# A change to a kernel

A Trainium2 kernel in Tile for eight cores. Each change is traced through the code before it is run; then its result is given, and at the end why.

## The inputs

From the reference program:

~~~python
D_MODEL = 1024
BATCH = 1
SEQ = 2048
DEPTH = 1
GRID_W = 64
D_MIX = 1024
EPS = 1e-6
HG_HEADS = 4
HG_DK = 128
HG_DV = 128
HG_KW = HG_HEADS * HG_DK
HG_VW = HG_HEADS * HG_DV
CHUNK = 64
ATT_HEADS = 8
ATT_KV_HEADS = 2
ATT_DH = 64
ATT_GROUP = ATT_HEADS // ATT_KV_HEADS
ATT_QW = ATT_HEADS * ATT_DH
ATT_KVW = ATT_KV_HEADS * ATT_DH
ROPE_THETA = 10000.0
Q_BLOCK = 128
D_IN = 2 * HG_KW + HG_KW + 2 * HG_VW + ATT_QW + 2 * ATT_KVW
D_FF = -(-8 * D_MODEL // (3 * 256)) * 256
kernel_name = "hybrid_hgrn2_axial_gqa_encoder"
_drawn_inputs = setup_float32
def setup_float32(seed: int = 0) -> dict:
    key = jax.random.key(0)
    ks = jax.random.split(key, 16)
    f32 = jnp.float32
    gain = lambda k, shape: 1.0 + 0.02 * jax.random.normal(k, shape, f32)
    return {
        "x": jax.random.normal(ks[0], (BATCH, SEQ, D_MODEL), f32),
        "norm1_w": gain(ks[1], (DEPTH, D_MODEL)),
        "w_in": jax.random.normal(ks[2], (DEPTH, D_MODEL, D_IN), f32) * D_MODEL ** -0.5,
        "lb_logits": 0.5 * jax.random.normal(ks[3], (2, DEPTH + 1, HG_KW), f32),
        "hg_norm_w": gain(ks[4], (DEPTH, HG_DV)),
        "q_norm_w": gain(ks[5], (DEPTH, ATT_DH)),
        "k_norm_w": gain(ks[6], (DEPTH, ATT_DH)),
        "att_norm_w": gain(ks[7], (DEPTH, ATT_QW)),
        "w_out": jax.random.normal(ks[8], (DEPTH, D_MIX, D_MODEL), f32) * D_MIX ** -0.5,
        "norm2_w": gain(ks[9], (DEPTH, D_MODEL)),
        "w_gate_up": jax.random.normal(ks[10], (DEPTH, D_MODEL, 2 * D_FF), f32) * D_MODEL ** -0.5,
        "w_down": jax.random.normal(ks[11], (DEPTH, D_FF, D_MODEL), f32) * D_FF ** -0.5,
        "final_norm_w": gain(ks[12], (D_MODEL,)),
    }
def setup_float32(seed=0):
    import zlib
    import numpy as np
    out = dict(_drawn_inputs(seed))
    spreads = {}
    factors = {'lb_logits': 3.491,
     'hg_norm_w': 7.853,
     'q_norm_w': 4.456,
     'k_norm_w': 4.398,
     'att_norm_w': 4.717,
     'norm2_w': 4.733,
     'final_norm_w': 2.893}
    for name, (base, spread) in spreads.items():
        noise = np.random.default_rng([zlib.crc32(name.encode()), seed]).standard_normal(out[name].shape)
        drawn = base * np.exp(spread * noise) if base else spread * noise
        out[name] = jnp.asarray(drawn.astype(out[name].dtype))
    for name, factor in factors.items():
        out[name] = (out[name] * factor).astype(out[name].dtype)
    return out
def setup_inputs():
    return {k: jnp.asarray(v).astype(jnp.bfloat16) for k, v in setup_float32(0).items()}
~~~

## The kernel

This version passes the check below.

~~~python
import numpy as np
import concourse.bass as bass
from concourse import mybir
from concourse.kernels.custom_comms.mesh import tile_mesh_allgather_device, tile_mesh_alltoall_device
ACT = mybir.ActivationFunctionType
ALU = mybir.AluOpType
AX = mybir.AxisListType
F32 = mybir.dt.float32
BF = mybir.dt.bfloat16
U8 = mybir.dt.uint8
GROUPS = [list(range(8))]
ROW = ("core_a", "core_b", "hbm")
EPS = 1e-6
def input_shard_spec():
    return {"x": (None, ROW, None)}
def _rope_table():
    t = np.arange(2048)
    freqs = 10000.0 ** (-np.arange(0, 32, 2, dtype=np.float32) / np.float32(32))
    row = (t // 64).astype(np.float32)
    col = (t % 64).astype(np.float32)
    ang = np.concatenate([row[:, None] * freqs, col[:, None] * freqs], axis=-1).astype(np.float32)
    return np.concatenate([np.cos(ang), np.sin(ang)], axis=-1).astype(np.float32)
def _masks():
    s = np.arange(128)[:, None]
    t = np.arange(128)[None, :]
    return np.concatenate([s <= t, s >= t], axis=1).astype(np.uint8)
def kernel(tc, ins, outs):
    nc = tc.nc
    out = outs[0][0]
    x_in = ins["x"][0]
    w_in = ins["w_in"][0].rearrange("(k p) c -> p k c", p=128)
    w_out = ins["w_out"][0].rearrange("(k p) c -> p k c", p=128)
    w_gu = ins["w_gate_up"][0].rearrange("(k p) c -> p k c", p=128)
    w_dn = ins["w_down"][0].rearrange("(k p) c -> p k c", p=128)
    rope_dram = nc.inline_tensor(_rope_table(), name="rope_tab")
    mask_dram = nc.inline_tensor(_masks(), name="mask_tab")
    ident_dram = nc.inline_tensor(np.eye(128, dtype=np.float32).astype(mybir.dt.np(BF)) if hasattr(mybir.dt, "np") else _bf_eye(), name="ident_tab")
    pid = nc.sync.partition_id()
    V, S, G, T, D = nc.vector, nc.scalar, nc.gpsimd, nc.tensor, nc.sync
    def bc(ap, shape):
        return ap.to_broadcast(shape)
    from contextlib import ExitStack
    with ExitStack() as st:
        P = st.enter_context(tc.sbuf_pool(name="persist", bufs=1))
        W = st.enter_context(tc.sbuf_pool(name="wts", bufs=1))
        R = st.enter_context(tc.sbuf_pool(name="rot", bufs=2))
        PS = st.enter_context(tc.psum_pool(name="ps", bufs=2))
        eps_t = P.tile([128, 1], F32, name="eps_t")
        V.memset(eps_t[:], EPS)
        warm = P.tile([128, 1], F32, name="warm")
        S.activation(warm[:], eps_t[:], ACT.Tanh)
        x_sb = P.tile([128, 2, 1024], BF, name="x_sb")
        for t in range(2):
            D.dma_start(out=x_sb[:, t, :], in_=x_in[t * 128:(t + 1) * 128, :])
        n1b = P.tile([128, 1024], BF, name="n1b", tag="bw", bufs=1)
        D.dma_start(out=n1b[:], in_=ins["norm1_w"][0].partition_broadcast(128))
        ident = P.tile([128, 128], BF, name="ident")
        D.dma_start(out=ident[:], in_=ident_dram[:, :])
        prow = P.tile([64, 128], BF, name="prow")
        G.memset(prow[:], 0.0)
        S.dma_start(out=prow[0:8, :], in_=ins["norm1_w"][0].rearrange("(k p) -> k p", p=128))
        S.dma_start(out=prow[8:12, :], in_=ins["att_norm_w"][0].rearrange("(k p) -> k p", p=128))
        S.dma_start(out=prow[12:13, :], in_=ins["hg_norm_w"][:, :])
        S.dma_start(out=prow[13:21, :], in_=ins["lb_logits"][0].rearrange("l (h p) -> (l h) p", p=128))
        S.dma_start(out=prow[21:29, :], in_=ins["lb_logits"][1].rearrange("l (h p) -> (l h) p", p=128))
        D1 = dict(tag="u8", bufs=11)
        D2 = dict(tag="d2", bufs=11)
        S.dma_start(out=prow[29:37, :], in_=ins["norm2_w"][0].rearrange("(k p) -> k p", p=128))
        wkv = W.tile([128, 8, 256], BF, name="wkv", **D2)
        D.dma_start(out=wkv[:], in_=w_in[:, :, 3072:3328])
        rope = P.tile([128, 2, 64], F32, name="rope")
        D.dma_start(out=rope[:], in_=rope_dram[bass.ds(pid * 256, 256), :].rearrange("(t p) c -> p t c", p=128))
        qkw = P.tile([128, 2, 64], BF, name="qkw")
        S.dma_start(out=qkw[:, 0, :], in_=ins["q_norm_w"][0].partition_broadcast(128))
        S.dma_start(out=qkw[:, 1, :], in_=ins["k_norm_w"][0].partition_broadcast(128))
        wsec = {}
        def load_sec(name, c0):
            w = W.tile([128, 8, 512], BF, name="w_" + name, **D1)
            D.dma_start(out=w[:], in_=w_in[:, :, c0:c0 + 512])
            wsec[name] = w
        load_sec("ff", 512)
        load_sec("fb", 1024)
        load_sec("uq", 0)
        mask = P.tile([128, 2, 128], U8, name="mask")
        D.dma_start(out=mask[:], in_=mask_dram[:, :].rearrange("p (d t) -> p d t", d=2))
        load_sec("ug", 2048)
        load_sec("aq", 2560)
        load_sec("ui", 1536)
        vr = W.tile([128, 2, 1024], BF, name="vr", **D2)
        vi = vr[:, 0, :].rearrange("p (t f) -> p t f", t=2)
        rmask = vr[:, 1, :]
        mS = W.tile([128, 2, 2, 4, 128], BF, name="mS", **D2)
        ones = P.tile([128, 128], BF, name="ones")
        G.memset(ones[:], 1.0)
        nhalf = P.tile([128, 16], F32, name="nhalf")
        G.memset(nhalf[:], -0.5)
        G.memset(mS[:], 0.0)
        G.memset(rmask, 1.0)
        G.memset(rmask.rearrange("p (c t) -> p c t", t=64)[:, :, 0:1], 0.0)
        pT_ps = PS.tile([128, 64], BF, name="pT_ps", tag="mm")
        T.transpose(pT_ps[:, 0:64], prow[0:64, :], ident[0:64, 0:64])
        pT = P.tile([128, 37], F32, name="pT")
        V.tensor_copy(out=pT[:], in_=pT_ps[:, 0:37])
        n2w = pT[:, 29:37]
        n1w = pT[:, 0:8]
        attw = pT[:, 8:12]
        hgw_half = P.tile([128, 1], F32, name="hgw_half")
        V.tensor_scalar(out=hgw_half[:], in0=pT[:, 12:13], scalar1=0.5, scalar2=None, op0=ALU.mult)
        lbv = pT[:, 13:29].rearrange("p (d l h) -> p d l h", d=2, l=2)
        lth = P.tile([128, 2, 4], F32, name="lth")
        V.tensor_tensor(out=lth[:], in0=lbv[:, :, 0, :], in1=lbv[:, :, 1, :], op=ALU.subtract)
        S.activation(lth[:], lth[:], ACT.Tanh, scale=0.5)
        Ac = P.tile([128, 2, 4], F32, name="Ac")
        Bc = P.tile([128, 2, 4], F32, name="Bc")
        nAc = P.tile([128, 2, 4], F32, name="nAc")
        V.tensor_scalar(out=Ac[:], in0=lth[:], scalar1=-0.25, scalar2=0.25, op0=ALU.mult, op1=ALU.add)
        V.tensor_scalar(out=Bc[:], in0=lth[:], scalar1=0.25, scalar2=0.75, op0=ALU.mult, op1=ALU.add)
        V.tensor_scalar(out=nAc[:], in0=lth[:], scalar1=0.25, scalar2=-0.25, op0=ALU.mult, op1=ALU.add)
        def rstd_of(dst, ss, n, inv):
            G.tensor_scalar(out=dst, in0=ss, scalar1=inv, scalar2=EPS, op0=ALU.mult, op1=ALU.add)
            G.tensor_tensor(out=dst, in0=dst, in1=nhalf[:, 0:n], op=ALU.pow)
        hT = W.tile([128, 8, 256], BF, name="hT", **D2)
        for t in range(2):
            h = R.tile([128, 1024], BF, name="h", tag="hrow")
            ss = R.tile([128, 1], F32, name="ss1", tag="ss1")
            S.activation(h[:], x_sb[:, t, :], ACT.Square, accum_out=ss[:])
            rs = R.tile([128, 1], F32, name="rs1", tag="rs1")
            rstd_of(rs[:], ss[:], 1, 1.0 / 1024)
            V.scalar_tensor_tensor(out=h[:], in0=x_sb[:, t, :], scalar=rs[:], in1=n1b[:], op0=ALU.mult, op1=ALU.mult)
            hp = PS.tile([128, 8, 128], BF, name="hp", tag="mm")
            for k in range(8):
                T.transpose(hp[:, k, :], h[:, k * 128:(k + 1) * 128], ident[:])
            V.tensor_copy(out=hT[:, 0:4, t * 128:(t + 1) * 128], in_=hp[:, 0:4])
            S.copy(out=hT[:, 4:8, t * 128:(t + 1) * 128], in_=hp[:, 4:8])
        rt = P.tile([128, 2, 2, 4, 32], F32, name="rt")
        for qk in range(2):
            wv = qkw[:, qk, :].rearrange("p (j e) -> p j e", e=2)
            for t in range(2):
                for kind, (cs, e) in enumerate([(0, 0), (1, 1), (1, 0), (0, 1)]):
                    sc = 0.125 if qk == 0 else 1.0
                    V.scalar_tensor_tensor(out=rt[:, t, qk, kind, :], in0=rope[:, t, cs * 32:cs * 32 + 32], scalar=sc,
                                           in1=wv[:, :, e], op0=ALU.mult, op1=ALU.mult)
        def rope_norm(ps_ap, nh, t, qk, dst_view):
            sqx = W.tile([128, 2, 8, 64], F32, name="sqx", **D2)
            sq = sqx[:, 0]
            S.activation(sq[:, 0:nh, :], ps_ap, ACT.Square)
            ssq = R.tile([128, 8], F32, name="ssq", tag="ssq")
            V.tensor_reduce(out=ssq[:, 0:nh], in_=sq[:, 0:nh, :], op=ALU.add, axis=AX.X)
            rq = R.tile([128, 8], F32, name="rq", tag="rq")
            rstd_of(rq[:, 0:nh], ssq[:, 0:nh], nh, 1.0 / 64)
            xn = sqx[:, 1]
            V.tensor_tensor(out=xn[:, 0:nh, :], in0=ps_ap, in1=bc(rq[:, 0:nh].unsqueeze(2), [128, nh, 64]), op=ALU.mult)
            xv = xn[:, 0:nh, :].rearrange("p h (j e) -> p h j e", e=2)
            tmp = W.tile([128, 4, 8, 32], F32, name="ropetmp", **D2)
            for kind, e in enumerate([0, 1, 0, 1]):
                eng = V if kind < 2 else G
                eng.tensor_tensor(out=tmp[:, kind, 0:nh, :], in0=xv[:, :, :, e],
                                  in1=bc(rt[:, t, qk, kind, :].unsqueeze(1), [128, nh, 32]), op=ALU.mult)
            V.tensor_tensor(out=dst_view[:, :, 0:32], in0=tmp[:, 0, 0:nh, :], in1=tmp[:, 1, 0:nh, :], op=ALU.subtract)
            G.tensor_tensor(out=dst_view[:, :, 32:64], in0=tmp[:, 2, 0:nh, :], in1=tmp[:, 3, 0:nh, :], op=ALU.add)
        kvp = P.tile([128, 772], BF, name="kvp")
        KV = P.tile([128, 8, 772], BF, name="KV")
        vview = kvp[:, 512:772].rearrange("p (t v d) -> p t v d", t=2, v=2)
        G.memset(vview[:, :, :, 64:65], 1.0)
        kv_ps = []
        for t in range(2):
            ps = PS.tile([128, 512], F32, name="kv_ps", tag="pv")
            for k in range(8):
                T.matmul(ps[:, 0:256], lhsT=hT[:, k, t * 128:(t + 1) * 128], rhs=wkv[:, k, :], start=(k == 0), stop=(k == 7))
            kv_ps.append(ps)
        for t in range(2):
            ps = kv_ps[t]
            S.copy(out=vview[:, t, :, 0:64], in_=ps[:, 128:256].rearrange("p (v d) -> p v d", v=2))
            kn = R.tile([128, 2, 64], F32, name="kn", tag="kn", bufs=1)
            rope_norm(ps[:, 0:128].rearrange("p (v d) -> p v d", v=2), 2, t, 1, kn[:])
            kz = R.tile([128, 2, 128], BF, name="kz", tag="kz")
            kT_ps = PS.tile([128, 2, 128], BF, name="kT_ps", tag="mm")
            for v in range(2):
                hi, lo = (slice(0, 64), slice(64, 128)) if v == 0 else (slice(64, 128), slice(0, 64))
                V.tensor_copy(out=kz[:, v, hi], in_=kn[:, v, :])
                V.tensor_tensor(out=kz[:, v, lo], in0=kn[:, v, :], in1=kz[:, v, hi], op=ALU.subtract)
                G.memset(kz[:, v, lo.start:lo.start + 1], 1.0)
                T.transpose(kT_ps[:, v, :], kz[:, v, :], ident[:])
            V.tensor_copy(out=kvp[:, 0:512].rearrange("p (v c) -> p v c", v=2)[:, :, t * 128:(t + 1) * 128], in_=kT_ps[:])
        tile_mesh_allgather_device(tc, KV[:], kvp[:], "R p f -> S p R f", replica_groups=GROUPS)
        def proj_T(name, use):
            for hh in range(2):
                ps = PS.tile([128, 2, 256], F32, name="pT_" + name, tag="st", bufs=4)
                for i in range(2):
                    h = hh * 2 + i
                    for k in range(8):
                        T.matmul(ps[:, i, :], lhsT=wsec[name][:, k, h * 128:(h + 1) * 128], rhs=hT[:, k, :],
                                 start=(k == 0), stop=(k == 7))
                use(slice(hh * 512, hh * 512 + 512), ps[:].rearrange("p h t -> p (h t)"))
        tg = W.tile([128, 2, 1024], F32, name="tg", **D1)
        gg = W.tile([128, 2, 1032], F32, name="gg", **D1)
        bb = W.tile([128, 2, 1024], F32, name="bb", **D1)
        EE = W.tile([128, 4, 1024], BF, name="EE", **D1)
        qk3 = W.tile([128, 4, 1024], BF, name="qk3", **D1)
        sv_all = EE[:].bitcast(F32).rearrange("p a f -> p (a f)").rearrange("p (a f) -> p a f", a=2)
        last = []
        G.memset(gg[:, :, 0:8], 0.0)
        def silu_of(idx):
            def use(cs, ps):
                sv = sv_all[:, idx // 3, cs]
                last.append(S.activation(sv, ps, ACT.Tanh, scale=0.5))
                V.scalar_tensor_tensor(out=qk3[:, idx, cs], in0=sv, scalar=1.0, in1=ps, op0=ALU.add, op1=ALU.mult)
            return use
        for d, name in ((0, "ff"), (1, "fb")):
            proj_T(name, lambda cs, ps: S.activation(tg[:, d, cs], ps, ACT.Tanh, scale=0.5))
        proj_T("uq", silu_of(0))
        proj_T("ug", silu_of(3))
        q_ps = []
        for t in range(2):
            ps = PS.tile([128, 512], F32, name="q_ps", tag="pv")
            for k in range(8):
                T.matmul(ps[:], lhsT=hT[:, k, t * 128:(t + 1) * 128], rhs=wsec["aq"][:, k, :], start=(k == 0), stop=(k == 7))
            q_ps.append(ps)
        for t in range(2):
            ps = PS.tile([128, 512], F32, name="i_ps", tag="mm")
            for k in range(8):
                T.matmul(ps[:], lhsT=hT[:, k, t * 128:(t + 1) * 128], rhs=wsec["ui"][:, k, :], start=(k == 0), stop=(k == 7))
            S.copy(out=vi[:, t, :], in_=ps[:])
        qz = {}
        for t in range(2):
            ps = q_ps[t]
            qn = W.tile([128, 8, 2, 64], BF, name="qn", **D2)
            rope_norm(ps[:].rearrange("p (h d) -> p h d", d=64), 8, t, 0, qn[:, :, 0, :])
            G.tensor_copy(out=qn[:, :, 1, :], in_=qn[:, :, 0, :])
            G.memset(qn[:, 0:4, 1, 0:1], 0.0)
            G.memset(qn[:, 4:8, 0, 0:1], 0.0)
            for v in range(2):
                qT_ps = PS.tile([128, 4, 128], BF, name="qT_ps", tag="mm")
                for g in range(4):
                    T.transpose(qT_ps[:, g, :], qn[:, v * 4 + g, :, :].rearrange("p v d -> p (v d)"), ident[:])
                z = P.tile([128, 4, 128], BF, name=f"qz{t}{v}")
                S.copy(out=z[:], in_=qT_ps[:])
                qz[t, v] = z
        qin = W.tile([128, 2, 1024], BF, name="qin", **D2)
        kin = W.tile([128, 2, 1024], BF, name="kin", **D2)
        qx = W.tile([128, 2, 1024], BF, name="qx", **D2)
        kE = W.tile([128, 2, 1024], BF, name="kE", **D2)
        pq = W.tile([128, 2, 2, 512], BF, name="pq", **D2)
        with tc.issue_after(last[-1].ins):
            pre = S.preload_act_table_set("natural_log_exp_and_others")
        for d in range(2):
            for h in range(4):
                hs = slice(h * 256, (h + 1) * 256)
                with tc.issue_after(pre.ins):
                    S.activation(gg[:, d, 8 + h * 256:8 + (h + 1) * 256], tg[:, d, hs], ACT.Ln,
                                 bias=Bc[:, d, h:h + 1], scale=Ac[:, d, h:h + 1])
                G.tensor_scalar(out=qk3[:, 1 + d, hs], in0=tg[:, d, hs], scalar1=nAc[:, d, h:h + 1],
                                scalar2=Ac[:, d, h:h + 1], op0=ALU.mult, op1=ALU.add)
        V.tensor_tensor_scan(out=bb[:, 0, :], data0=rmask, data1=gg[:, 0, 8:1032], initial=0.0, op0=ALU.mult, op1=ALU.add)
        V.tensor_tensor_scan(out=bb[:, 1, :], data0=gg[:, 1, 7:1031], data1=rmask, initial=0.0, op0=ALU.add, op1=ALU.mult)
        b4 = bb[:].rearrange("p d (h c t) -> p d h c t", h=4, c=4)
        g4 = gg[:, 1, 8:1032].rearrange("p (h c t) -> p h c t", h=4, c=4)
        ref = P.tile([128, 2, 4, 4], F32, name="ref")
        tot = P.tile([128, 2, 4, 4], F32, name="tot")
        dif = P.tile([128, 2, 4, 4], F32, name="dif")
        V.tensor_copy(out=ref[:, 0], in_=b4[:, 0, :, :, 31])
        V.tensor_copy(out=tot[:, 0], in_=b4[:, 0, :, :, 63])
        V.tensor_copy(out=ref[:, 1], in_=b4[:, 1, :, :, 32])
        V.tensor_tensor(out=tot[:, 1], in0=b4[:, 1, :, :, 63], in1=g4[:, :, :, 63], op=ALU.add)
        for d in range(2):
            bv = bb[:, d, :].rearrange("p (hc t) -> p hc t", t=64)
            V.tensor_tensor(out=bv, in0=bv, in1=bc(ref[:, d].rearrange("p h c -> p (h c)").unsqueeze(2), [128, 16, 64]),
                            op=ALU.subtract)
            S.activation(EE[:, 2 * d + 1, :], bb[:, d, :], ACT.Exp, scale=(-1.0 if d == 0 else 1.0))
        V.tensor_tensor(out=dif[:], in0=tot[:], in1=ref[:], op=ALU.subtract)
        sca = P.tile([128, 2, 2, 4, 4], F32, name="sca")
        scb = P.tile([128, 2, 4, 6], F32, name="scb")
        V.memset(scb[:], 0.0)
        pairs = P.tile([128, 2, 4, 2], F32, name="pairs")
        for d in range(2):
            fi, se, t2 = d, 1 - d, 1 - d
            lr = (dif if d == 0 else ref)[:, d].rearrange("p h (t i) -> p h t i", i=2)
            br = (ref if d == 0 else dif)[:, d].rearrange("p h (t i) -> p h t i", i=2)
            to = tot[:, d].rearrange("p h (t i) -> p h t i", i=2)
            kEl = sca[:, 0, d].rearrange("p h (t i) -> p h t i", i=2)
            qxl = sca[:, 1, d].rearrange("p h (t i) -> p h t i", i=2)
            V.tensor_tensor(out=kEl[:, :, :, fi], in0=lr[:, :, :, fi], in1=to[:, :, :, se], op=ALU.add)
            V.tensor_copy(out=kEl[:, :, :, se], in_=lr[:, :, :, se])
            V.tensor_tensor(out=pairs[:, d], in0=lr[:, :, :, fi], in1=br[:, :, :, se], op=ALU.add)
            V.tensor_copy(out=qxl[:, :, :, fi], in_=br[:, :, :, fi])
            V.tensor_tensor(out=qxl[:, :, :, se], in0=br[:, :, :, se], in1=to[:, :, :, fi], op=ALU.add)
            V.tensor_copy(out=scb[:, d, :, 2:4], in_=qxl[:, :, t2, :])
            V.tensor_reduce(out=scb[:, d, :, 4:5], in_=to[:, :, t2, :], op=ALU.add, axis=AX.X)
            V.tensor_reduce(out=scb[:, d, :, 5:6], in_=to[:, :, 1 - t2, :], op=ALU.add, axis=AX.X)
            V.tensor_tensor(out=qxl[:, :, t2, :], in0=qxl[:, :, t2, :], in1=bc(scb[:, d, :, 5:6], [128, 4, 2]), op=ALU.add)
            V.tensor_tensor(out=scb[:, d, :, 5:6], in0=scb[:, d, :, 4:5], in1=scb[:, d, :, 5:6], op=ALU.add)
        S.activation(sca[:], sca[:], ACT.Exp)
        S.activation(scb[:], scb[:], ACT.Exp)
        S.activation(pairs[:], pairs[:], ACT.Exp)
        def ck(ap):
            return ap.rearrange("p (hc t) -> p hc t", t=64)
        def per_chunk(ap):
            return bc(ap.rearrange("p h c -> p (h c)").unsqueeze(2), [128, 16, 64])
        kT = W.tile([128, 2, 2, 4, 128], BF, name="kT", **D2)
        for d in range(2):
            S.activation(EE[:, 2 * d, :], bb[:, d, :], ACT.Exp, scale=(1.0 if d == 0 else -1.0))
            V.tensor_tensor(out=kin[:, d, :], in0=qk3[:, 1 + d, :], in1=EE[:, 2 * d + 1, :], op=ALU.mult)
            V.tensor_tensor(out=ck(kE[:, d, :]), in0=ck(kin[:, d, :]), in1=per_chunk(sca[:, 0, d]), op=ALU.mult)
            for t in range(2):
                ps = PS.tile([128, 4, 128], BF, name="kinT", tag="pv")
                for h in range(4):
                    T.transpose(ps[:, h, :], kE[:, d, h * 256 + t * 128:h * 256 + (t + 1) * 128], ident[:])
                S.copy(out=kT[:, d, t], in_=ps[:])
        T0b = W.tile([128, 2, 4, 128], BF, name="T0b", **D2)
        snd = W.tile([128, 8, 66], F32, name="snd", **D2)
        rcx = W.tile([128, 10, 66], F32, name="rcx", **D2)
        snd4 = snd[:].bitcast(BF)[:, :, 0:128].rearrange("p (h f) (d v) -> p d h f v", f=2, d=2)
        sndd = snd[:, :, 64:66].rearrange("p (h f) d -> p d h f", f=2)
        for d in range(2):
            ct = []
            for t in (d, 1 - d):
                ps = PS.tile([128, 4, 128], F32, name="ctr", tag="pv")
                for h in range(4):
                    T.matmul(ps[:, h, :], lhsT=kT[:, d, t, h, :], rhs=vi[:, t, h * 128:(h + 1) * 128],
                             start=(h == 0), stop=True, skip_group_check=True)
                ct.append(ps)
            S.copy(out=T0b[:, d], in_=ct[0][:])
            cs = R.tile([128, 4, 128], F32, name="cs", tag="cs", bufs=1)
            G.tensor_tensor(out=cs[:], in0=T0b[:, d], in1=bc(scb[:, d, :, 4:5], [128, 4, 128]), op=ALU.mult)
            V.tensor_tensor(out=snd4[:, d], in0=ct[1][:].rearrange("p h (f v) -> p h f v", f=2),
                            in1=cs[:].rearrange("p h (f v) -> p h f v", f=2), op=ALU.add)
            V.tensor_copy(out=sndd[:, d], in_=bc(scb[:, d, :, 5:6], [128, 4, 2]))
        tile_mesh_alltoall_device(tc, rcx[:, 1:9, :], snd[:], replica_groups=GROUPS)
        for d in range(2):
            fi, se, t2 = d, 1 - d, 1 - d
            V.tensor_tensor(out=qin[:, d, :], in0=qk3[:, 0, :], in1=EE[:, 2 * d, :], op=ALU.mult)
            kv_ = kin[:, d, :].rearrange("p (ht i s) -> p ht i s", i=2, s=64)
            qv_ = qin[:, d, :].rearrange("p (h t i s) -> p h t i s", t=2, i=2, s=64)
            kp = pq[:, d, 0, :].rearrange("p (h t s) -> p h t s", t=2, s=64)
            G.tensor_tensor(out=kp.rearrange("p h t s -> p (h t) s"), in0=kv_[:, :, fi, :],
                            in1=bc(pairs[:, d].rearrange("p h t -> p (h t)").unsqueeze(2), [128, 8, 64]), op=ALU.mult)
            qs = pq[:, d, 1, :].rearrange("p (h i s) -> p h i s", i=2, s=64)
            for i in range(2):
                G.tensor_tensor(out=qs[:, :, i, :], in0=qv_[:, :, t2, i, :], in1=bc(scb[:, d, :, 2 + i:3 + i], [128, 4, 64]), op=ALU.mult)
            for t in range(2):
                ps = PS.tile([128, 4, 128], F32, name="sc_ps", tag="pv")
                for h in range(4):
                    cs_ = slice(h * 256 + t * 128, h * 256 + (t + 1) * 128)
                    T.matmul(ps[:, h, :], lhsT=kin[:, d, cs_], rhs=qin[:, d, cs_], start=True, stop=True)
                    T.matmul(ps[fi * 64:fi * 64 + 64, h, se * 64:se * 64 + 64], lhsT=kp[:, h, t, :],
                             rhs=qv_[:, h, t, se, :], start=True, stop=True)
                V.copy_predicated(out=mS[:, d, t], mask=bc(mask[:, d, :].unsqueeze(1), [128, 4, 128]), data=ps[:])
        oS = W.tile([128, 1024], F32, name="oS", **D2)
        for hp_ in range(2):
            oT = PS.tile([128, 2, 256], F32, name="oT", tag="pv")
            first = True
            for i in range(2):
                h = hp_ * 2 + i
                for d in range(2):
                    t2 = 1 - d
                    for t in range(2):
                        T.matmul(oT[:, i, t * 128:(t + 1) * 128], lhsT=vi[:, t, h * 128:(h + 1) * 128], rhs=mS[:, d, t, h, :],
                                 start=first, stop=False, skip_group_check=True)
                        first = False
                    T.matmul(oT[:, i, t2 * 128:t2 * 128 + 128], lhsT=T0b[:, d, h, :], rhs=pq[:, d, 1, h * 128:(h + 1) * 128],
                             start=False, stop=(d == 1), skip_group_check=True)
            S.copy(out=oS[:, hp_ * 512:hp_ * 512 + 512], in_=oT[:].rearrange("p h t -> p (h t)"))
        for d in range(2):
            G.tensor_tensor(out=ck(qx[:, d, :]), in0=ck(qin[:, d, :]), in1=per_chunk(sca[:, 1, d]), op=ALU.mult)
        nms = {}
        pvs = {}
        def pass1(t):
            mx = R.tile([128, 2, 4, 4], F32, name="mx", tag="mx")
            for g in range(4):
                for j in range(4):
                    for v in range(2):
                        s1 = PS.tile([128, 512], F32, name="s1", tag="st", bufs=4)
                        T.matmul(s1[:], lhsT=qz[t, v][:, g, :], rhs=KV[:, 2 * j:2 * j + 2, v * 256:v * 256 + 256], start=True, stop=True)
                        V.tensor_reduce(out=mx[:, v, g, j:j + 1], in_=s1[:], op=ALU.max, axis=AX.X)
                    yield
            nm = R.tile([128, 2, 4], BF, name="nm", tag="nm")
            V.tensor_reduce(out=nm[:], in_=mx[:], op=ALU.max, axis=AX.X, negate=True)
            nms[t] = nm
        def pass2(t):
            nm = nms[t]
            for v in range(2):
                mp = PS.tile([128, 4, 128], F32, name="mp", tag="pv" if t == 0 else "mm")
                for g in range(4):
                    T.matmul(mp[:, g, :], lhsT=bc(nm[:, v, g:g + 1], [128, 128]), rhs=ident[:], start=True, stop=True)
                r = 64 if v == 0 else 0
                S.copy(out=qz[t, v][r:r + 1, :, :], in_=mp[r:r + 1, :, :])
            pv = [PS.tile([128, 4, 65], F32, name="pv", tag="pv") for v in range(2)]
            for kt in range(16):
                s, hh = kt // 2, kt % 2
                for v in range(2):
                    sp = PS.tile([128, 512], F32, name="sT", tag="st", bufs=4)
                    T.matmul(sp[:], lhsT=KV[:, s, v * 256 + hh * 128:v * 256 + (hh + 1) * 128],
                             rhs=qz[t, v][:].rearrange("p g q -> p (g q)"), start=True, stop=True)
                    pt = R.tile([128, 4, 128], BF, name="pt", tag="pt", bufs=6)
                    S.activation(pt[:].rearrange("p g q -> p (g q)"), sp[:], ACT.Exp)
                    for g in range(4):
                        T.matmul(pv[v][:, g, :], lhsT=pt[:, g, :],
                                 rhs=KV[:, s, 512 + hh * 130 + v * 65:512 + hh * 130 + (v + 1) * 65],
                                 start=(kt == 0 and g == 0), stop=(kt == 15), skip_group_check=True)
                yield
            pvs[t] = pv
        def att_out(t):
            pv = pvs[t]
            rl = R.tile([128, 2, 4, 1], F32, name="rl", tag="rl")
            o = R.tile([128, 2, 4, 64], F32, name="oatt", tag="ra", bufs=1)
            for v in range(2):
                V.reciprocal(out=rl[:, v], in_=pv[v][:, :, 64:65])
                V.tensor_tensor(out=o[:, v], in0=pv[v][:, :, 0:64], in1=bc(rl[:, v], [128, 4, 64]), op=ALU.mult)
            of = o[:].rearrange("p v g d -> p (v g d)")
            jk = R.tile([128, 512], BF, name="jk", tag="jb")
            ss = R.tile([128, 1], F32, name="ssa", tag="ssa")
            S.activation(jk[:], of, ACT.Square, accum_out=ss[:])
            rs = R.tile([128, 1], F32, name="rsa", tag="rsa")
            rstd_of(rs[:], ss[:], 1, 1.0 / 512)
            ob = R.tile([128, 512], BF, name="ob", tag="ob")
            V.tensor_scalar(out=ob[:], in0=of, scalar1=rs[:], scalar2=None, op0=ALU.mult)
            ps = PS.tile([128, 4, 128], BF, name="oTp", tag="mm" if t == 0 else "pv")
            for j in range(4):
                T.transpose(ps[:, j, :], ob[:, j * 128:(j + 1) * 128], ident[:])
            V.tensor_tensor(out=mixT[:, t, 4:8, :], in0=ps[:], in1=bc(attw.unsqueeze(2), [128, 4, 128]), op=ALU.mult)
        def both(a, b):
            live = [a, b]
            while live:
                for g in list(live):
                    if next(g, live) is live:
                        live.remove(g)
        p1 = pass1(0)
        for _ in range(8):
            next(p1)
        rcb = rcx[:].bitcast(BF)
        stb = W.tile([128, 8, 2, 64], BF, name="stb", **D2)
        st32 = W.tile([128, 2, 8, 64], F32, name="st32", **D2)
        EG = mybir.EngineType
        man = ExitStack()
        man.enter_context(tc.manual_schedule(engines={EG.DVE, EG.PE, EG.Activation}))
        if True:
            V.memset(st32[:, 0, 0, :], 0.0)
            V.memset(st32[:, 1, 7, :], 0.0)
            for i in range(7):
                r = 7 - i
                V.scalar_tensor_tensor(out=st32[:, 0, i + 1, :], in0=st32[:, 0, i, :], scalar=rcx[:, i + 1, 64:65],
                                       in1=rcb[:, i + 1, 0:64], op0=ALU.mult, op1=ALU.add)
                V.scalar_tensor_tensor(out=st32[:, 1, r - 1, :], in0=st32[:, 1, r, :], scalar=rcx[:, r + 1, 65:66],
                                       in1=rcb[:, r + 1, 64:128], op0=ALU.mult, op1=ALU.add)
            V.tensor_copy(out=stb[:], in_=st32[:].rearrange("p d r v -> p r d v"))
        Sst = W.tile([128, 8, 2, 64], BF, name="Sst", **D2)
        if True:
            tile_mesh_alltoall_device(tc, Sst[:].rearrange("p r d v -> p r (d v)"), stb[:].rearrange("p r d v -> p r (d v)"),
                                      replica_groups=GROUPS)
        Sv = W.tile([128, 2, 4, 128], BF, name="Sv", **D2)
        mixT = P.tile([128, 2, 8, 128], BF, name="mixT")
        oF = W.tile([128, 1024], F32, name="oF", **D2)
        osq = W.tile([128, 1024], BF, name="osq", **D2)
        rn = W.tile([128, 1024], F32, name="rn", **D2)
        hgw_q = P.tile([128, 1], F32, name="hgw_q")
        for _ in p1:
            pass
        if True:
            V.tensor_scalar(out=hgw_q[:], in0=hgw_half[:], scalar1=0.5, scalar2=None, op0=ALU.mult)
            for d in range(2):
                V.tensor_copy(out=Sv[:, d].rearrange("p h (f v) -> p h f v", f=2),
                              in_=Sst[:, :, d, :].rearrange("p (h f) v -> p h f v", f=2))
            for hp_ in range(2):
                cs2 = slice(hp_ * 512, hp_ * 512 + 512)
                oX = PS.tile([128, 2, 256], F32, name="oX", tag="mm")
                for i in range(2):
                    h = hp_ * 2 + i
                    for d in range(2):
                        T.matmul(oX[:, i, :], lhsT=Sv[:, d, h], rhs=qx[:, d, h * 256:(h + 1) * 256], start=(d == 0), stop=(d == 1))
                V.tensor_tensor(out=oF[:, cs2], in0=oX[:].rearrange("p h t -> p (h t)"), in1=oS[:, cs2], op=ALU.add)
                S.activation(osq[:, cs2], oF[:, cs2], ACT.Square, scale=0.5)
                nrm = PS.tile([128, 512], F32, name="nrm", tag="mm")
                T.matmul(nrm[:], lhsT=ones[:], rhs=osq[:, cs2], start=True, stop=True)
                S.activation(rn[:, cs2], nrm[:], ACT.Ln, scale=1.0 / 128, bias=eps_t[:])
            for hp_ in range(2):
                cs2 = slice(hp_ * 512, hp_ * 512 + 512)
                S.activation(rn[:, cs2], rn[:, cs2], ACT.Exp, scale=-0.5)
                V.scalar_tensor_tensor(out=oF[:, cs2], in0=oF[:, cs2], scalar=hgw_q[:], in1=rn[:, cs2], op0=ALU.mult, op1=ALU.mult)
                V.tensor_tensor(out=mixT[:, :, 2 * hp_:2 * hp_ + 2, :].rearrange("p t h s -> p h t s"),
                                in0=oF[:, cs2].rearrange("p (h t s) -> p h t s", h=2, t=2),
                                in1=qk3[:, 3, cs2].rearrange("p (h t s) -> p h t s", h=2, t=2), op=ALU.mult)
        fnw = P.tile([128, 1024], BF, name="fnw", tag="bw", bufs=1)
        D.dma_start(out=fnw[:], in_=ins["final_norm_w"][:].partition_broadcast(128))
        wo = []
        for half in range(2):
            w = W.tile([128, 8, 512], BF, name="wo", **D1)
            D.dma_start(out=w[:], in_=w_out[:, :, half * 512:(half + 1) * 512])
            wo.append(w)
        gu = {}
        def load_gu(c):
            w = W.tile([128, 8, 2, 256], BF, name="gu", **D1)
            for j in range(2):
                D.dma_start(out=w[:, :, j, :], in_=w_gu[:, :, j * 2816 + c * 256:j * 2816 + (c + 1) * 256])
            gu[c] = w
        for c in range(11):
            load_gu(c)
        dn = []
        for c in range(11):
            w = W.tile([128, 2, 1024], BF, name="dn", **D2)
            D.dma_start(out=w[:], in_=w_dn[:, 2 * c:2 * c + 2, :])
            dn.append(w)
        x1 = {}
        h2T = {}
        def outproj(t):
            x1t = P.tile([128, 1024], F32, name=f"x1_{t}")
            x1[t] = x1t
            for half in range(2):
                ps = PS.tile([128, 512], F32, name="op", tag="mm")
                for k in range(8):
                    T.matmul(ps[:], lhsT=mixT[:, t, k, :], rhs=wo[half][:, k, :], start=(k == 0), stop=(k == 7))
                V.tensor_tensor(out=x1t[:, half * 512:(half + 1) * 512], in0=ps[:], in1=x_sb[:, t, half * 512:(half + 1) * 512], op=ALU.add)
            h = R.tile([128, 1024], BF, name="h2", tag="hrow")
            ss = R.tile([128, 1], F32, name="ss2", tag="ss1")
            S.activation(h[:], x1t[:], ACT.Square, accum_out=ss[:])
            rs = R.tile([128, 1], F32, name="rs2", tag="rs1")
            rstd_of(rs[:], ss[:], 1, 1.0 / 1024)
            V.tensor_scalar(out=h[:], in0=x1t[:], scalar1=rs[:], scalar2=None, op0=ALU.mult)
            hp = PS.tile([128, 8, 128], BF, name="h2p", tag="mm")
            for k in range(8):
                T.transpose(hp[:, k, :], h[:, k * 128:(k + 1) * 128], ident[:])
            h2 = P.tile([128, 8, 128], BF, name=f"h2T_{t}")
            V.tensor_tensor(out=h2[:], in0=hp[:], in1=bc(n2w.unsqueeze(2), [128, 8, 128]), op=ALU.mult)
            h2T[t] = h2
        acts = {}
        fall = {}
        def gate_up(t):
            act = R.tile([128, 22, 128], BF, name="act", tag="act", bufs=1)
            for c in (range(11) if t == 0 else [2, 3, 4, 5, 6, 7, 8, 9, 10, 0, 1]):
                ps = PS.tile([128, 2, 2, 128], F32, name="gu_ps", tag="mm")
                for j in range(2):
                    for f in range(2):
                        for k in range(8):
                            T.matmul(ps[:, j, f, :], lhsT=gu[c][:, k, j, f * 128:(f + 1) * 128], rhs=h2T[t][:, k, :],
                                     start=(k == 0), stop=(k == 7))
                th = R.tile([128, 2, 128], F32, name="th", tag="th")
                S.activation(th[:], ps[:, 0], ACT.Tanh, scale=0.5)
                sg = R.tile([128, 2, 128], F32, name="sg", tag="sg")
                V.scalar_tensor_tensor(out=sg[:], in0=th[:], scalar=1.0, in1=ps[:, 0], op0=ALU.add, op1=ALU.mult)
                V.tensor_tensor(out=act[:, 2 * c:2 * c + 2, :], in0=sg[:], in1=ps[:, 1], op=ALU.mult)
            acts[t] = act
        def down(t):
            act = acts[t]
            x2 = x1[t]
            ss2 = R.tile([128, 2], F32, name="ssf", tag="ssf")
            for half in range(2):
                ps = PS.tile([128, 512], F32, name="dn_ps", tag="mm")
                for f in range(22):
                    T.matmul(ps[:], lhsT=act[:, f, :], rhs=dn[f // 2][:, f % 2, half * 512:(half + 1) * 512],
                             start=(f == 0), stop=(f == 21))
                hs = slice(half * 512, (half + 1) * 512)
                V.scalar_tensor_tensor(out=x2[:, hs], in0=ps[:], scalar=0.5, in1=x1[t][:, hs], op0=ALU.mult, op1=ALU.add)
                junk = R.tile([128, 512], BF, name="junk3", tag="jb")
                S.activation(junk[:], x2[:, hs], ACT.Square, accum_out=ss2[:, half:half + 1])
            fin = R.tile([128, 1024], BF, name="fin", tag="hrow")
            fall[t] = [W.tile([128, 8, 512], BF, name="fall", **D1) for _ in range(2)]
            ss = R.tile([128, 1], F32, name="ss3", tag="ss1")
            V.tensor_tensor(out=ss[:], in0=ss2[:, 0:1], in1=ss2[:, 1:2], op=ALU.add)
            rs = R.tile([128, 1], F32, name="rs3", tag="rs1")
            rstd_of(rs[:], ss[:], 1, 1.0 / 1024)
            ov = out.rearrange("(r t p) f -> t p r f", t=2, p=128)
            with tc.collective(replica_groups=GROUPS, shared_outs=[f[:] for f in fall[t]], sems=2) as cc:
                for half in range(2):
                    hs = slice(half * 512, (half + 1) * 512)
                    V.scalar_tensor_tensor(out=fin[:, hs], in0=x2[:, hs], scalar=rs[:], in1=fnw[:, hs], op0=ALU.mult, op1=ALU.mult)
                    cc.remote_dma_broadcast_einops(fall[t][half][:], fin[:, hs], remote_sem=cc.sems[half], repeat="R p f -> S p R f")
                for half in range(2):
                    cc.wait_inc(cc.sems[half], 16, acquire=[fall[t][half][:]])
            for half in range(2):
                hs = slice(half * 512, (half + 1) * 512)
                D.dma_start(out=ov[t][:, :, hs], in_=fall[t][half][:])
        p2 = pass2(1)
        both(pass2(0), pass1(1))
        for _ in range(2):
            next(p2)
        att_out(0)
        outproj(0)
        for _ in p2:
            pass
        man.close()
        att_out(1)
        gate_up(0)
        outproj(1)
        down(0)
        load_gu(0)
        load_gu(1)
        gate_up(1)
        down(1)
def _bf_eye():
    import ml_dtypes
    return np.eye(128).astype(ml_dtypes.bfloat16)
~~~

## The check

Each version is built for the chip and then run in the instruction-level simulator with its race detector on. The run must end, and the outputs must be finite and agree with the reference within bounds. A version can fail by a data race, a semaphore race, a deadlock, NaN or inf, wrong values, a read of memory that it has not written, or a refusal by the build. The simulator fills memory that was never written with NaN and refuses most reads of bytes that still belong to an earlier tile. Tile gives a tile its slot at its first write; tiles of one tag take their slots in the order in which the code first writes them, while other ready work may be reordered; a deadlock over slots is found when the kernel is built.

## Change 1, to the kernel above

~~~diff
--- before.py
+++ after.py
@@ -240,7 +240,8 @@
         kin = W.tile([128, 2, 1024], BF, name="kin", **D2)
         qx = W.tile([128, 2, 1024], BF, name="qx", **D2)
         kE = W.tile([128, 2, 1024], BF, name="kE", **D2)
-        pq = W.tile([128, 2, 2, 512], BF, name="pq", **D2)
+        kp = W.tile([128, 2, 1024], BF, name="kp", **D2)
+        qs = W.tile([128, 2, 512], BF, name="qs", **D2)
         with tc.issue_after(last[-1].ins):
             pre = S.preload_act_table_set("natural_log_exp_and_others")
         for d in range(2):
@@ -271,7 +272,8 @@
         sca = P.tile([128, 2, 2, 4, 4], F32, name="sca")
         scb = P.tile([128, 2, 4, 6], F32, name="scb")
         V.memset(scb[:], 0.0)
-        pairs = P.tile([128, 2, 4, 2], F32, name="pairs")
+        pairs = P.tile([128, 2, 4, 4], F32, name="pairs")
+        G.memset(pairs[:], 0.0)
         for d in range(2):
             fi, se, t2 = d, 1 - d, 1 - d
             lr = (dif if d == 0 else ref)[:, d].rearrange("p h (t i) -> p h t i", i=2)
@@ -281,7 +283,7 @@
             qxl = sca[:, 1, d].rearrange("p h (t i) -> p h t i", i=2)
             V.tensor_tensor(out=kEl[:, :, :, fi], in0=lr[:, :, :, fi], in1=to[:, :, :, se], op=ALU.add)
             V.tensor_copy(out=kEl[:, :, :, se], in_=lr[:, :, :, se])
-            V.tensor_tensor(out=pairs[:, d], in0=lr[:, :, :, fi], in1=br[:, :, :, se], op=ALU.add)
+            V.tensor_tensor(out=pairs[:, d].rearrange("p h (t i) -> p h t i", i=2)[:, :, :, fi], in0=lr[:, :, :, fi], in1=br[:, :, :, se], op=ALU.add)
             V.tensor_copy(out=qxl[:, :, :, fi], in_=br[:, :, :, fi])
             V.tensor_tensor(out=qxl[:, :, :, se], in0=br[:, :, :, se], in1=to[:, :, :, fi], op=ALU.add)
             V.tensor_copy(out=scb[:, d, :, 2:4], in_=qxl[:, :, t2, :])
@@ -329,21 +331,17 @@
         for d in range(2):
             fi, se, t2 = d, 1 - d, 1 - d
             V.tensor_tensor(out=qin[:, d, :], in0=qk3[:, 0, :], in1=EE[:, 2 * d, :], op=ALU.mult)
-            kv_ = kin[:, d, :].rearrange("p (ht i s) -> p ht i s", i=2, s=64)
             qv_ = qin[:, d, :].rearrange("p (h t i s) -> p h t i s", t=2, i=2, s=64)
-            kp = pq[:, d, 0, :].rearrange("p (h t s) -> p h t s", t=2, s=64)
-            G.tensor_tensor(out=kp.rearrange("p h t s -> p (h t) s"), in0=kv_[:, :, fi, :],
-                            in1=bc(pairs[:, d].rearrange("p h t -> p (h t)").unsqueeze(2), [128, 8, 64]), op=ALU.mult)
-            qs = pq[:, d, 1, :].rearrange("p (h i s) -> p h i s", i=2, s=64)
+            G.tensor_tensor(out=ck(kp[:, d, :]), in0=ck(kin[:, d, :]), in1=per_chunk(pairs[:, d]), op=ALU.mult)
             for i in range(2):
-                G.tensor_tensor(out=qs[:, :, i, :], in0=qv_[:, :, t2, i, :], in1=bc(scb[:, d, :, 2 + i:3 + i], [128, 4, 64]), op=ALU.mult)
+                G.tensor_tensor(out=qs[:, d, :].rearrange("p (h i s) -> p h i s", i=2, s=64)[:, :, i, :], in0=qv_[:, :, t2, i, :],
+                                in1=bc(scb[:, d, :, 2 + i:3 + i], [128, 4, 64]), op=ALU.mult)
             for t in range(2):
                 ps = PS.tile([128, 4, 128], F32, name="sc_ps", tag="pv")
-                for h in range(4):
-                    cs_ = slice(h * 256 + t * 128, h * 256 + (t + 1) * 128)
-                    T.matmul(ps[:, h, :], lhsT=kin[:, d, cs_], rhs=qin[:, d, cs_], start=True, stop=True)
-                    T.matmul(ps[fi * 64:fi * 64 + 64, h, se * 64:se * 64 + 64], lhsT=kp[:, h, t, :],
-                             rhs=qv_[:, h, t, se, :], start=True, stop=True)
+                for i, kk in ((fi, kin), (se, kp)):
+                    for h in range(4):
+                        T.matmul(ps[:, h, i * 64:i * 64 + 64], lhsT=kk[:, d, h * 256 + t * 128:h * 256 + (t + 1) * 128],
+                                 rhs=qv_[:, h, t, i, :], start=True, stop=True)
                 V.copy_predicated(out=mS[:, d, t], mask=bc(mask[:, d, :].unsqueeze(1), [128, 4, 128]), data=ps[:])
         oS = W.tile([128, 1024], F32, name="oS", **D2)
         for hp_ in range(2):
@@ -357,7 +355,7 @@
                         T.matmul(oT[:, i, t * 128:(t + 1) * 128], lhsT=vi[:, t, h * 128:(h + 1) * 128], rhs=mS[:, d, t, h, :],
                                  start=first, stop=False, skip_group_check=True)
                         first = False
-                    T.matmul(oT[:, i, t2 * 128:t2 * 128 + 128], lhsT=T0b[:, d, h, :], rhs=pq[:, d, 1, h * 128:(h + 1) * 128],
+                    T.matmul(oT[:, i, t2 * 128:t2 * 128 + 128], lhsT=T0b[:, d, h, :], rhs=qs[:, d, h * 128:(h + 1) * 128],
                              start=False, stop=(d == 1), skip_group_check=True)
             S.copy(out=oS[:, hp_ * 512:hp_ * 512 + 512], in_=oT[:].rearrange("p h t -> p (h t)"))
         for d in range(2):
@@ -385,7 +383,9 @@
                 r = 64 if v == 0 else 0
                 S.copy(out=qz[t, v][r:r + 1, :, :], in_=mp[r:r + 1, :, :])
             pv = [PS.tile([128, 4, 65], F32, name="pv", tag="pv") for v in range(2)]
-            for kt in range(16):
+            pvs[t] = pv
+            pts = {}
+            def scores(kt):
                 s, hh = kt // 2, kt % 2
                 for v in range(2):
                     sp = PS.tile([128, 512], F32, name="sT", tag="st", bufs=4)
@@ -393,12 +393,21 @@
                              rhs=qz[t, v][:].rearrange("p g q -> p (g q)"), start=True, stop=True)
                     pt = R.tile([128, 4, 128], BF, name="pt", tag="pt", bufs=6)
                     S.activation(pt[:].rearrange("p g q -> p (g q)"), sp[:], ACT.Exp)
+                    pts[kt, v] = pt
+            def values(kt):
+                s, hh = kt // 2, kt % 2
+                for v in range(2):
                     for g in range(4):
-                        T.matmul(pv[v][:, g, :], lhsT=pt[:, g, :],
+                        T.matmul(pv[v][:, g, :], lhsT=pts[kt, v][:, g, :],
                                  rhs=KV[:, s, 512 + hh * 130 + v * 65:512 + hh * 130 + (v + 1) * 65],
                                  start=(kt == 0 and g == 0), stop=(kt == 15), skip_group_check=True)
+            scores(0)
+            yield
+            for kt in range(1, 16):
+                scores(kt)
                 yield
-            pvs[t] = pv
+                values(kt - 1)
+            values(15)
         def att_out(t):
             pv = pvs[t]
             rl = R.tile([128, 2, 4, 1], F32, name="rl", tag="rl")
@@ -418,14 +427,14 @@
             for j in range(4):
                 T.transpose(ps[:, j, :], ob[:, j * 128:(j + 1) * 128], ident[:])
             V.tensor_tensor(out=mixT[:, t, 4:8, :], in0=ps[:], in1=bc(attw.unsqueeze(2), [128, 4, 128]), op=ALU.mult)
-        def both(a, b):
-            live = [a, b]
+        def run(*streams):
+            live = list(streams)
             while live:
                 for g in list(live):
                     if next(g, live) is live:
                         live.remove(g)
         p1 = pass1(0)
-        for _ in range(8):
+        for _ in range(6):
             next(p1)
         rcb = rcx[:].bitcast(BF)
         stb = W.tile([128, 8, 2, 64], BF, name="stb", **D2)
@@ -453,32 +462,35 @@
         osq = W.tile([128, 1024], BF, name="osq", **D2)
         rn = W.tile([128, 1024], F32, name="rn", **D2)
         hgw_q = P.tile([128, 1], F32, name="hgw_q")
-        for _ in p1:
-            pass
-        if True:
-            V.tensor_scalar(out=hgw_q[:], in0=hgw_half[:], scalar1=0.5, scalar2=None, op0=ALU.mult)
-            for d in range(2):
-                V.tensor_copy(out=Sv[:, d].rearrange("p h (f v) -> p h f v", f=2),
-                              in_=Sst[:, :, d, :].rearrange("p (h f) v -> p h f v", f=2))
+        V.tensor_scalar(out=hgw_q[:], in0=hgw_half[:], scalar1=0.5, scalar2=None, op0=ALU.mult)
+        def hg_out():
+            V.tensor_copy(out=Sv[:, 0].rearrange("p h (f v) -> p h f v", f=2),
+                          in_=Sst[:, :, 0, :].rearrange("p (h f) v -> p h f v", f=2))
+            G.tensor_copy(out=Sv[:, 1].rearrange("p h (f v) -> p h f v", f=2),
+                          in_=Sst[:, :, 1, :].rearrange("p (h f) v -> p h f v", f=2))
+            yield
+            cs2 = [slice(0, 512), slice(512, 1024)]
+            oX = [PS.tile([128, 2, 256], F32, name="oX", tag="mm") for _ in range(2)]
             for hp_ in range(2):
-                cs2 = slice(hp_ * 512, hp_ * 512 + 512)
-                oX = PS.tile([128, 2, 256], F32, name="oX", tag="mm")
                 for i in range(2):
                     h = hp_ * 2 + i
                     for d in range(2):
-                        T.matmul(oX[:, i, :], lhsT=Sv[:, d, h], rhs=qx[:, d, h * 256:(h + 1) * 256], start=(d == 0), stop=(d == 1))
-                V.tensor_tensor(out=oF[:, cs2], in0=oX[:].rearrange("p h t -> p (h t)"), in1=oS[:, cs2], op=ALU.add)
-                S.activation(osq[:, cs2], oF[:, cs2], ACT.Square, scale=0.5)
-                nrm = PS.tile([128, 512], F32, name="nrm", tag="mm")
-                T.matmul(nrm[:], lhsT=ones[:], rhs=osq[:, cs2], start=True, stop=True)
-                S.activation(rn[:, cs2], nrm[:], ACT.Ln, scale=1.0 / 128, bias=eps_t[:])
+                        T.matmul(oX[hp_][:, i, :], lhsT=Sv[:, d, h], rhs=qx[:, d, h * 256:(h + 1) * 256], start=(d == 0), stop=(d == 1))
+                V.tensor_tensor(out=oF[:, cs2[hp_]], in0=oX[hp_][:].rearrange("p h t -> p (h t)"), in1=oS[:, cs2[hp_]], op=ALU.add)
+                S.activation(osq[:, cs2[hp_]], oF[:, cs2[hp_]], ACT.Square, scale=0.5)
+                yield
+            nrm = [PS.tile([128, 512], F32, name="nrm", tag="mm") for _ in range(2)]
             for hp_ in range(2):
-                cs2 = slice(hp_ * 512, hp_ * 512 + 512)
-                S.activation(rn[:, cs2], rn[:, cs2], ACT.Exp, scale=-0.5)
-                V.scalar_tensor_tensor(out=oF[:, cs2], in0=oF[:, cs2], scalar=hgw_q[:], in1=rn[:, cs2], op0=ALU.mult, op1=ALU.mult)
+                T.matmul(nrm[hp_][:], lhsT=ones[:], rhs=osq[:, cs2[hp_]], start=True, stop=True)
+                S.activation(rn[:, cs2[hp_]], nrm[hp_][:], ACT.Ln, scale=1.0 / 128, bias=eps_t[:])
+                S.activation(rn[:, cs2[hp_]], rn[:, cs2[hp_]], ACT.Exp, scale=-0.5)
+                yield
+            for hp_ in range(2):
+                V.scalar_tensor_tensor(out=oF[:, cs2[hp_]], in0=oF[:, cs2[hp_]], scalar=hgw_q[:], in1=rn[:, cs2[hp_]], op0=ALU.mult, op1=ALU.mult)
                 V.tensor_tensor(out=mixT[:, :, 2 * hp_:2 * hp_ + 2, :].rearrange("p t h s -> p h t s"),
-                                in0=oF[:, cs2].rearrange("p (h t s) -> p h t s", h=2, t=2),
-                                in1=qk3[:, 3, cs2].rearrange("p (h t s) -> p h t s", h=2, t=2), op=ALU.mult)
+                                in0=oF[:, cs2[hp_]].rearrange("p (h t s) -> p h t s", h=2, t=2),
+                                in1=qk3[:, 3, cs2[hp_]].rearrange("p (h t s) -> p h t s", h=2, t=2), op=ALU.mult)
+                yield
         fnw = P.tile([128, 1024], BF, name="fnw", tag="bw", bufs=1)
         D.dma_start(out=fnw[:], in_=ins["final_norm_w"][:].partition_broadcast(128))
         wo = []
@@ -494,11 +506,6 @@
             gu[c] = w
         for c in range(11):
             load_gu(c)
-        dn = []
-        for c in range(11):
-            w = W.tile([128, 2, 1024], BF, name="dn", **D2)
-            D.dma_start(out=w[:], in_=w_dn[:, 2 * c:2 * c + 2, :])
-            dn.append(w)
         x1 = {}
         h2T = {}
         def outproj(t):
@@ -568,15 +575,24 @@
             for half in range(2):
                 hs = slice(half * 512, (half + 1) * 512)
                 D.dma_start(out=ov[t][:, :, hs], in_=fall[t][half][:])
-        p2 = pass2(1)
-        both(pass2(0), pass1(1))
+        run(p1)
+        p2 = pass2(0)
+        p1 = pass1(1)
         for _ in range(2):
             next(p2)
+            next(p1)
+        run(hg_out(), p2, p1)
+        man.close()
+        dn = []
+        for c in range(11):
+            w = W.tile([128, 2, 1024], BF, name="dn", **D2)
+            D.dma_start(out=w[:], in_=w_dn[:, 2 * c:2 * c + 2, :])
+            dn.append(w)
+        p2 = pass2(1)
+        next(p2)
         att_out(0)
         outproj(0)
-        for _ in p2:
-            pass
-        man.close()
+        run(p2)
         att_out(1)
         gate_up(0)
         outproj(1)
~~~

### Trace

1. Hunks in order.
- Tile `pq` [128,2,2,512] becomes `kp` [128,2,1024] and `qs` [128,2,512], all of tag `d2` (11 slots).
- `pairs` grows from [128,2,4,2] to [128,2,4,4] with a Pool memset, and its add writes a strided slice.
- The masked scores use column blocks (`kin` for `fi`, `kp` for `se`) into `sc_ps` (tag `pv`).
- The T0b matmul reads `qs`.
- `pass2` splits into `scores` and `values`, one step apart (`st`, `pt`, `pv`).
- `both` becomes `run`; six early steps instead of eight.
- The output block becomes generator `hg_out` (tag `mm`; one copy moved to Pool).
- The `dn` loads move after `man.close()`, which itself moves before `pass2(1)`.

2. `pairs` values. `G.memset(pairs[:], 0.0)` fills all 16 chunk entries per direction. The DVE add then writes `[:, :, :, fi]`, of shape [128,4,2], the same as `lr[:, :, :, fi]`. Does the `se` half hold something sensible? `S.activation(pairs[:], pairs[:], ACT.Exp)` turns its zeros into 1. Memset, add and Exp touch one tile, so Tile orders them. For d=0 chunks 0 and 2 hold the decay and 1 and 3 hold 1; for d=1 the halves swap.

3. `kp`. `per_chunk(pairs[:, d])` gives [128,16,64] with index h*4+t*2+i, and `ck(kin[:, d, :])` has column h*256+t*128+i*64+s, the same chunk order. All 1024 columns of `kp[:, d]` are written before the matmul. Both operands lie in SBUF, so Pool may handle them.

4. Scores. For d=0, t=0, h=0 the first block is `ps[:, 0, 0:64]` = `kin[:, 0, 0:128]` transposed times `qv_[:, 0, 0, 0, :]`, all 128 keys against the first 64 queries. The second is `ps[:, 0, 64:128]`, where keys 0–63 carry the decay and 64–127 carry 1. The old code wrote the full product and then overwrote rows `fi*64`, columns `se*64` with the decayed product, so each selected entry agrees. For d=1, `fi`=1 and the roles swap consistently with the mask `s >= t`. Queries in `fi` against keys in `se` still use plain `kin`, and the mask drops them.

5. PSUM bits there. Eight matmuls share the bank, each with `start=True, stop=True`. The Trainium skill's PSUM page says a first matmul clears bits over the bank, not data, and overwrites its own columns. No group stays open, and the eight blocks cover all 512 columns before `copy_predicated` reads. This closes.

6. `qs`. Both i trips fill 64 columns per head, and `qs[:, d, h * 128:(h + 1) * 128]` covers exactly i=0 and 1. The T0b matmul reads bytes written under that name.

7. Does the extra `d2` tile exhaust 11 slots? By the first write of `qs`, the possible holders are vr, mS, kin, kE, kT, T0b, snd, rcx, qin, kp and qs: eleven even if kE, kT and snd are still held. `oS` then needs a slot; kE goes after its transposes and kT after the `ctr` matmuls, both earlier in code. After the oT matmuls vr, mS, T0b, kp and qs leave. The next set is rcx, oS, qx, st32, stb, Sst, Sv, oF, osq and rn: ten. Eleven `dn` tiles follow the last reader of all of them. No cycle.

8. Space. `pairs` grows by 64 bytes. With 32-byte rounding, visible pools are: persist 45824, rot 30528, `u8` 11*8256 = 90816, `d2` 45056; total 212224. Against about 212,800 there are about 600 bytes spare. Any scratch of the collective helpers is left out, but it was there at 64 bytes less and the printed sum fits.

9. Tag `u8` and the delayed `hg_out`. Six sections plus tg, gg, bb, EE and qk3 make 11. `wo` and `gu` loads now stand before `run(hg_out(), p2, p1)` in code, while `qk3[:, 3, ...]` is read inside it. Ten slots are free without qk3: two `wo` and gu 0–7. Can gu 8 block its own release? It waits for qk3, whose last reader `hg_out` needs Sst, qx, oS and PSUM, never gu. gu 9 and 10 then take gu 0 and 1 after gate_up(0) trips c=0 and 1, before trips 9 and 10. `wo` stays until outproj(1), which needs att_out(1) and, through the slot order of tag `mm`, gate_up(0), both earlier in code. The second gu 0 and gu 1 and `fall` follow as before. No cycle.

10. `pass2` pipeline. The first `next(p2)` does mp, row copies and scores(0); the second does scores(1). In `run` the third does values(0) and scores(2). A middle trip does values(7), scores(9). The last resume does values(14), values(15). Live `pt` tiles reach four, of six slots. Every kt from 0 to 15 is scored and consumed once; `start` occurs only at kt=0, g=0 and `stop` at kt=15. `pts[kt, v]` is set before its read, with `v` and `t` local.

11. PSUM tags. In `pv`, mp0 and mp1 release on their S.copy, then the two pv tiles take the banks at values(0). In `mm`, oX0 and oX1 fill two banks, and nrm0 and nrm1 wait for the DVE adds, issued a step earlier. In `st`, each s1 or sT is followed at once by its reducer or Exp, so four suffice. Under the manual order every wait points at earlier code.

12. After `man.close()`. Pass2(1) opens with two mp in `mm`, then oTp, two op and h2p. Its pv tiles need `att_out(0)` to read the older pv, and that stands before `run(p2)`. `att_out(1)` writes oTp in `pv` after both pv tiles are read through `ob`. Could scores run ahead and starve? At most three pairs of `pt` fit, and scores do not hold what att_out(0) needs. The values group opens with g=0 as the tile's first write; later kt writes the same regions, so they stay ordered.

13. Data readiness. `run(p1)` sets `nms[0]` before pass2(0) starts, and `run(hg_out(), p2, p1)` ends pass1(1), which sets `nms[1]`, before `pass2(1)`. Row r of `qz[1, v]` is overwritten only after pass1(1)'s reads, in code order on the same tile.

14. `hg_out` itself. Sv half 0 is by DVE, half 1 by Pool from SBUF; the oX matmuls read both after both writes. Does Pool's copy race another core's share of a Pool write? Its source is written by the collective, not by Pool. The two i-groups of oX each finish before the next start, so clearing bits harms nothing. rn goes Ln then Exp in place, then to DVE; mixT columns 0–3 are complete before outproj(0). `run` uses `live` as end sentinel, and yielded None never equals it.

15. Weighing. No fault has been found. The riskiest new access is the late read of qk3 with `wo` and `gu` queued ahead of it; the line `qk3[:, 3, cs2[hp_]]` needs nothing from those loads, so gu 8 merely waits. The remaining risk is the thin space margin and unseen scheduler detail. The forecast is that the version passes.

Verdict before the run: it passes the check (chance of passing: 85 in 100).

### Result

The version passed the check.

## Why change 1 passed

A near version deadlocked:

~~~text
concourse.bass_interp.DeadlockException: Deadlock detected!
Tile gu_884 (needed by I-885, InstDMACopy from kernel.py::505) is waiting for a slot of tag 'u8' of pool 'wts' (bufs=11); all of that tag's slots are held by gu_860, gu_863, gu_866, gu_869, gu_872, gu_875, gu_878, gu_881, qk3_314, wo_856, wo_858.
Tile dn_909 (needed by I-910, InstDMACopy from kernel.py::512) is waiting for a slot of tag 'd2' of pool 'wts' (bufs=11); all of that tag's slots are held by Sst_840, dn_893, dn_895, dn_897, dn_899, dn_901, dn_903, dn_905, dn_907, oS_751, qx_570.
If the tiles on a line above must be live at the same time, raise bufs= for their tag or give some of them another tag.
[cut]
~~~

From that version to this one:

~~~diff
--- before.py
+++ after.py
@@ -507,9 +507,4 @@
         for c in range(11):
             load_gu(c)
-        dn = []
-        for c in range(11):
-            w = W.tile([128, 2, 1024], BF, name="dn", **D2)
-            D.dma_start(out=w[:], in_=w_dn[:, 2 * c:2 * c + 2, :])
-            dn.append(w)
         x1 = {}
         h2T = {}
@@ -589,4 +584,9 @@
         run(hg_out(), p2, p1)
         man.close()
+        dn = []
+        for c in range(11):
+            w = W.tile([128, 2, 1024], BF, name="dn", **D2)
+            D.dma_start(out=w[:], in_=w_dn[:, 2 * c:2 * c + 2, :])
+            dn.append(w)
         p2 = pass2(1)
         next(p2)
~~~

The place most likely to break is tag `d2`, once the output block becomes the generator `hg_out`. Its tiles `Sv`, `oF`, `osq` and `rn` are first written only when `run(hg_out(), p2, p1)` executes.

The near version traced the eleven `dn` loads before that call. The stated rule decides the case: tiles of one tag are first written in code order, so all the `dn` tiles came ahead of `Sv`. Its message shows the eleven slots held by eight `dn` tiles plus `Sst_840`, `oS_751` and `qx_570`, with the ninth, `dn_909`, waiting. Those three are freed only by readers in `hg_out`, which first needs a slot for `Sv`, behind `dn_909`. The printed part does not name `Sv`; that link follows from the code and the stated order of first writes.

`gu_884` waits on `qk3_314`, whose last reader is also in `hg_out`: a consequence. In the passing version the ninth `gu` likewise waits for `qk3`, but nothing in `hg_out` waits for a `gu`.

The passing version places `dn = []` and its loop after `run(hg_out(), p2, p1)` and `man.close()`, so every earlier `d2` reader precedes the first `dn` write. In the original kernel the output block stood inline before the `dn` loop, which gave the same protection.

On a chip. No chip run of this version is shown, and a pass in the simulator leaves that open.

The trace in hindsight. The forecast was right. Step 7 decided it: it lists ten `d2` tiles after the oT matmuls, for eleven slots, and "Eleven `dn` tiles follow the last reader of all of them". The near version breaks exactly that.

One step is false. Step 11 says nrm0 and nrm1 "wait for the DVE adds, issued a step earlier"; the add on `oX[0]` is two resumes before the first `nrm` matmul, and the add on `oX[1]` two before the second.

Step 8's 212224 recounts, leaving about 600 bytes; it sets the helpers' scratch aside as left out. The pass settles that doubt about space for this build, and step 9's doubt about `gu` 8 waiting for `qk3`. Step 15 named the `qk3` read as riskiest; the near run shows the `d2` order was the sharper risk.

To carry over. When an inline block becomes a generator run later, recheck for each pool tag whether loads left at the old place now take their first writes ahead of the generator's own tiles while waiting for slots that only the generator frees.
